# A change to a kernel

A Trainium2 kernel in Tile. Each change is traced through the code before it is run; then its result is given, and at the end why.

## The inputs

From the reference program:

~~~python
D_MODEL = 1024
BATCH = 1
SEQ = 2048
DEPTH = 1
N_MIXERS = 4
EXPAND = 2
EXP_WIDTH = EXPAND * D_MODEL
CHUNK = 128
GM_HEADS = 8
GM_HEAD_DIM = EXP_WIDTH // GM_HEADS
CONV_WIDTH = 31
SHORT_CONV_WIDTH = 3
POOL_WINDOWS = (2, 4, 8, 16)
POOL_GROUP = EXP_WIDTH // len(POOL_WINDOWS)
EPS = 1e-6
N_GM = (DEPTH + 3) // N_MIXERS
N_CV = (DEPTH + 2) // N_MIXERS
N_SC = (DEPTH + 1) // N_MIXERS
N_PL = DEPTH // N_MIXERS
kernel_name = "hybrid_interleaved_conv_pool_gmlp_encoder"
_first_inputs = setup_inputs
_narrow_inputs = setup_inputs
~~~

The reference program's inputs, by name, type and shape:

~~~text
x: float32 [1, 2048, 1024]
c: float32 [1, 1024]
norm_g: float32 [1, 1024]
ada_w: float32 [1, 1024, 3072]
ada_b: float32 [1, 3072]
gm_w_in: float32 [1, 1024, 6144]
gm_ln_g: float32 [1, 2048]
gm_ln_b: float32 [1, 2048]
gm_sp_w: float32 [1, 8, 128, 128]
gm_sp_b: float32 [1, 8, 128]
gm_w_out: float32 [1, 2048, 1024]
cv_w_in: float32 [0, 1024, 6144]
cv_dw_w: float32 [0, 31, 2048]
cv_dw_b: float32 [0, 2048]
cv_ln_g: float32 [0, 2048]
cv_ln_b: float32 [0, 2048]
cv_w_out: float32 [0, 2048, 1024]
sc_w_in: float32 [0, 1024, 8192]
sc_conv_w: float32 [0, 3, 2048]
sc_w_out: float32 [0, 2048, 1024]
pl_w_in: float32 [0, 1024, 4096]
pl_w: float32 [0, 4, 512, 512]
pl_b: float32 [0, 4, 512]
pl_scale: float32 [0, 2048]
pl_w_out: float32 [0, 2048, 1024]
final_g: float32 [1024]
~~~

## The kernel

This version passes the check below. Lines that stand in the diff are not repeated here, as marked.

~~~python
from contextlib import ExitStack
import concourse.bass as bass
import concourse.tile as tile
from concourse import mybir
from concourse.masks import make_identity
from concourse._compat import with_exitstack
F32 = mybir.dt.float32
F32R = mybir.dt.float32r
BF16 = mybir.dt.bfloat16
AF = mybir.ActivationFunctionType
ALU = mybir.AluOpType
PSUM = bass.MemoryType.PSUM
DRAM = bass.MemoryType.DRAM
P = 128
EPS = 1e-6
@with_exitstack
def kernel_body(
    ctx: ExitStack,
    tc: tile.TileContext,
    x: bass.AP,
    c: bass.AP,
    norm_g: bass.AP,
    ada_w: bass.AP,
    ada_b: bass.AP,
    w_in: bass.AP,
    ln_g: bass.AP,
    ln_b: bass.AP,
    sp_w: bass.AP,
    sp_b: bass.AP,
    w_out: bass.AP,
    final_g: bass.AP,
    out: bass.AP,
):
    nc = tc.nc
    T, D = x.shape
    E = w_out.shape[0]
    H = sp_w.shape[0]
    NB = 2
    TB = T // NB
    HT = TB // 2
    NCH = TB // P
    KD = D // P
    KH = KD // 2
    KE = E // P
    FU = E // H
    FB = 512
    NDB = D // FB
    const = ctx.enter_context(tc.tile_pool(name="const", bufs=1))
    spool = ctx.enter_context(tc.tile_pool(name="spool", bufs=1))
# ... lines 50 to 55 stand in the diff
    dram = ctx.enter_context(tc.tile_pool(name="dram", bufs=1, space=DRAM))
    def acc_bank(name):
        return acc.tile([P, 512], F32, tag="acc", name=name)
    def aux_bank(name):
        return aux.tile([P, 512], F32, tag="aux", name=name)
    v_dram = [dram.tile([P, NCH, FU], F32, name=f"v_dram{j}") for j in range(H)]
    g_dram = [[dram.tile([P, TB], F32, name=f"g_dram{b}_{e}") for e in range(KE)] for b in range(NB)]
    h_dram = [dram.tile([P, TB], F32, name=f"h_dram{k}") for k in range(KD)]
    gate_dram = dram.tile([1, D], F32, name="gate_dram")
    addt_dram = dram.tile([P, KE, P], F32, name="addt_dram")
    ident = const.tile([P, P], F32, name="ident")
    make_identity(nc, ident)
    ones = const.tile([P, P], F32, name="ones")
    nc.vector.memset(ones, 1.0)
    mhalf = const.tile([P, NCH], F32, name="mhalf")
    nc.vector.memset(mhalf, -0.5)
    mscale = const.tile([P, KD], F32, name="mscale")
    mshift = const.tile([P, KD], F32, name="mshift")
    c_act = const.tile([P, KD], F32, name="c_act")
    lncols = const.tile([P, 2 * KE], F32, name="lncols")
    R_LG, R_LB = 0, KE
    spT = const.tile([P, H, P], F32, name="spT")
    wq = {
        "v": w_in[:, E:2 * E].rearrange("(k p) f -> p k f", p=P),
        "u": w_in[:, 0:E].rearrange("(k p) f -> p k f", p=P),
        "z": w_in[:, 2 * E:3 * E].rearrange("(k p) f -> p k f", p=P),
    }
    ada_v = ada_w.rearrange("(k p) n -> p k n", p=P)
    def rstd_of(ss, n, name):
        r = small.tile([P, n], F32, tag="rstd", name=name)
        m = small.tile([P, n], F32, tag="rstd_in", name=name + "_m")
        nc.vector.tensor_scalar(m, ss, 1.0 / D, EPS, op0=ALU.mult, op1=ALU.add)
        nc.gpsimd.tensor_tensor(r, m, mhalf[:, :n], op=ALU.pow)
        return r
    def normalize_x(pool, xt, name):
        sq = pool.tile([P, D], BF16, tag="sq", name=f"sq_{name}", bufs=1)
        ss = small.tile([P, 1], F32, tag="ss", name=f"ss_{name}")
        nc.scalar.activation(sq, xt, AF.Square, accum_out=ss)
        r = rstd_of(ss, 1, f"r_{name}")
        nc.vector.tensor_scalar(xt, xt, r, None, op0=ALU.mult)
    def split(hi, lo, src):
        nc.scalar.activation(hi, src, AF.Copy)
        nc.vector.tensor_tensor(lo, src, hi.bitcast(F32), op=ALU.subtract)
    def split_w(src, name, shape=(P, KH, P)):
        hi = whp.tile(list(shape), F32R, tag="hi", name=f"hi_{name}")
        lo = wlp.tile(list(shape), F32R, tag="lo", name=f"lo_{name}")
        split(hi, lo, src)
        return hi, lo
    def mm3(ps, sh, sl, mh, ml, first, last):
# ... lines 105 to 141 stand in the diff
                nc.vector.tensor_scalar(a, aw[:, :, k, :], c_act[:, k:k + 1], None, op0=ALU.mult)
            else:
                nc.vector.scalar_tensor_tensor(
                    a, aw[:, :, k, :], c_act[:, k:k + 1], a, op0=ALU.mult, op1=ALU.add
                )
        pm = aux_bank(f"pm_{j}")
        for s in range(2):
            for i in range(2):
                nc.tensor.matmul(
                    pm[:, s:s + 1], lhsT=am[:, i, s, :], rhs=ones[:, 0:1],
# ... lines 152 to 206 stand in the diff
            nc.sync.dma_start(raw, wq[self.kind][:, :, self.j * FU:(self.j + 1) * FU])
            self.b11, self.b12 = raw[:, 0:KH, 0:P], raw[:, 0:KH, P:FU]
            self.b21, self.b22 = raw[:, KH:KD, 0:P], raw[:, KH:KD, P:FU]
        def prod(self, i, w, name):
# ... lines 211 to 232 stand in the diff
            nc.vector.tensor_tensor(self.b11, self.b22, self.b11, op=ALU.subtract)
            self.ps5 = self.prod(S1, w, "p5")
        def p6(self):
            n = self.name
            w = split_w(self.b11, f"t2_{n}")
# ... lines 238 to 244 stand in the diff
            w = split_w(self.b22, f"b22_{self.name}")
            ps = self.prod(S4, w, "p3")
            self.c12 = self.tile("c12")
            self.add(ps, self.u4, self.c12)
            self.finish(self.c12)
        def p7(self):
            w = split_w(self.b12, f"t3_{self.name}")
            ps = self.prod(S3, w, "p7")
            self.add(ps, self.u4)
            self.finish(self.u4)
            self.add(ps, self.u2)
        def p4(self):
            w = split_w(self.b11, f"t4_{self.name}")
# ... lines 258 to 284 stand in the diff
        for ch in range(NCH):
            nc.vector.tensor_scalar(
# ... lines 287 to 293 stand in the diff
        for m in range(2):
            for f in range(2):
                cb = 2 * u.j + f
                pm = aux_bank(f"pmix_{u.name}_{m}_{f}")
                for i in range(NCH // 2):
                    nc.tensor.matmul(
                        pm[:, i * P:(i + 1) * P],
# ... lines 301 to 330 stand in the diff
        )
        ps = aux_bank(f"ps_sp_{g}")
        for i in range(4):
            nc.tensor.transpose(ps[:, i * P:(i + 1) * P], sp_sb[:, i, :], ident)
        nc.vector.tensor_copy(
            spT[:, 4 * g:4 * g + 4, :], ps.rearrange("p (h q) -> p h q", q=P)
        )
        ps = aux_bank(f"ps_rs_{g}")
        nc.tensor.matmul(ps, lhsT=ones, rhs=spT[:, 4 * g:4 * g + 4, :], start=True, stop=True)
        at = vp.tile([P, 4, 2, P], F32, tag="v", name=f"addt_{g}")
        for i in range(4):
            for f in range(2):
                cb = (4 * g + i) * 2 + f
                nc.vector.scalar_tensor_tensor(
                    at[:, i, f, :], ps[:, i * P:(i + 1) * P],
                    lncols[:, R_LB + cb:R_LB + cb + 1], spb[:, i, :],
                    op0=ALU.mult, op1=ALU.add,
                )
        nc.sync.dma_start(
            addt_dram[:, 8 * g:8 * g + 8, :], at.rearrange("p h f q -> p (h f) q")
        )
    def prepare_gate():
        gm = vp.tile([P, D], F32, tag="v", name="gm")
        for k2 in range(KD // 2):
            gw = wraw.tile([P, 2, D], F32, tag="raw", name=f"gw_{k2}")
            nc.sync.dma_start(gw, ada_v[:, 2 * k2:2 * k2 + 2, 2 * D:3 * D])
            for i in range(2):
                k = 2 * k2 + i
                if k == 0:
                    nc.vector.tensor_scalar(gm, gw[:, 0, :], c_act[:, 0:1], None, op0=ALU.mult)
                else:
                    nc.vector.scalar_tensor_tensor(
                        gm, gw[:, i, :], c_act[:, k:k + 1], gm, op0=ALU.mult, op1=ALU.add
                    )
        grow = vp.tile([P, D], F32, tag="v", name="grow")
        nc.sync.dma_start(grow[0:1, :], ada_b[:, 2 * D:3 * D])
        for b in range(NDB):
            ps = aux_bank(f"ps_gate_{b}")
            sl = slice(b * FB, (b + 1) * FB)
            nc.tensor.matmul(ps, lhsT=ones, rhs=gm[:, sl], start=True, stop=True)
            nc.vector.tensor_tensor(grow[0:1, sl], ps[0:1, :], grow[0:1, sl], op=ALU.add)
        nc.sync.dma_start(gate_dram, grow[0:1, :])
    def prepare_h(tp):
        xt = vp.tile([P, 2, D], F32, tag="v", name=f"x_1_{tp}")
# ... lines 375 to 384 stand in the diff
                    nc.tensor.transpose(
                        ps[:, (2 * kk + i) * P:(2 * kk + i + 1) * P],
                        xt[:, i, k * P:(k + 1) * P], ident,
# ... lines 388 to 450 stand in the diff
            fg = op.tile([P, D], F32, name=f"fg_{b}")
            nc.sync.dma_start(fg, final_g.rearrange("(o d) -> o d", o=1).broadcast_to([P, D]))
            for q in range(2):
                po = {}
                for ch in range(HT // P):
                    for db in range(NDB):
                        n = f"po_{b}_{q}_{ch}_{db}"
                        po[ch, db] = acc_bank(n) if len(po) < 6 else aux_bank(n)
                for e in range(KE):
# ... lines 460 to 469 stand in the diff
                        for db in range(NDB)
                    ]
                    for ch in range(HT // P):
                        cs = slice(ch * P, (ch + 1) * P)
                        for db in range(NDB):
# ... lines 475 to 491 stand in the diff
                    ss = small.tile([P, 1], F32, tag="ss", name=f"ssy_{b}_{q}_{ch}")
                    nc.scalar.activation(sq, y, AF.Square, accum_out=ss)
                    r = rstd_of(ss, 1, f"ry_{b}_{q}_{ch}")
                    nc.vector.scalar_tensor_tensor(y, y, r, fg, op0=ALU.mult, op1=ALU.mult)
                    nc.sync.dma_start(out[t0:t0 + P, :], y)
_INS = [
    "x", "c", "norm_g", "ada_w", "ada_b", "gm_w_in", "gm_ln_g", "gm_ln_b",
    "gm_sp_w", "gm_sp_b", "gm_w_out", "final_g",
]
def kernel(**inputs):
    import numpy as _np
    import concourse.bacc as _bacc
    import concourse.tile as _tile
    from concourse import mybir as _mybir
    from concourse.bass_utils import run_bass_kernel_spmd as _run
    nc = _bacc.Bacc("TRN2", target_bir_lowering=False, num_devices=1)
    arrays, args = {}, []
    for name in _INS:
        a = _np.asarray(inputs[name])
        if name in ("x", "ada_w", "gm_w_in", "gm_sp_w", "gm_sp_b", "gm_w_out"):
            a = a.reshape(a.shape[1:])
        a = _np.ascontiguousarray(a)
        arrays[f"in_{name}_dram"] = a
        args.append(
            nc.dram_tensor(
                f"in_{name}_dram", a.shape, _mybir.dt.from_np(a.dtype), kind="ExternalInput"
            ).ap()
        )
    shape = arrays["in_x_dram"].shape
    args.append(
        nc.dram_tensor("out_dram", shape, _mybir.dt.float32, kind="ExternalOutput").ap()
    )
    with _tile.TileContext(nc) as tc:
        kernel_body(tc, *args)
    r = _run(nc, [arrays], core_ids=[0])
    return r.results[0]["out_dram"].reshape((1, *shape))
~~~

## The check

Each version is built for the chip and then run in the instruction-level simulator with its race detector on. The run must end, and the outputs must be finite and agree with the reference within bounds. A version can fail by a data race, a semaphore race, a deadlock, NaN or inf, wrong values, a read of memory that it has not written, or a refusal by the build. The simulator fills memory that was never written with NaN and refuses most reads of bytes that still belong to an earlier tile. Tile gives a tile its slot at its first write; tiles of one tag take their slots in the order in which the code first writes them, while other ready work may be reordered; a deadlock over slots is found when the kernel is built.

## Change 1, to the kernel above

~~~diff
--- before.py
+++ after.py
@@ -50,6 +50,7 @@
     wraw = ctx.enter_context(tc.tile_pool(name="wraw", bufs=2))
     whp = ctx.enter_context(tc.tile_pool(name="whp", bufs=4))
     wlp = ctx.enter_context(tc.tile_pool(name="wlp", bufs=4))
+    cp = ctx.enter_context(tc.tile_pool(name="cp", bufs=14))
     small = ctx.enter_context(tc.tile_pool(name="small", bufs=2))
     acc = ctx.enter_context(tc.tile_pool(name="acc", bufs=6, space=PSUM))
     aux = ctx.enter_context(tc.tile_pool(name="aux", bufs=2, space=PSUM))
@@ -105,37 +106,31 @@
         nc.tensor.matmul(ps, lhsT=sh, rhs=mh, start=first, stop=False)
         nc.tensor.matmul(ps, lhsT=sh, rhs=ml, start=False, stop=False)
         nc.tensor.matmul(ps, lhsT=sl, rhs=mh, start=False, stop=last)
+    def c_tile(name, shape=(P, HT), dt=F32):
+        return cp.tile(list(shape), dt, tag="c", name=name)
     A11, A12, A22, S1, S2, S3, S4 = range(7)
-    def build_s(pool, b, k, lo_half, hi_half):
-        a11, a21 = lo_half[:, 0:HT], lo_half[:, HT:TB]
-        a12, a22 = hi_half[:, 0:HT], hi_half[:, HT:TB]
-        res = {}
-        def put(i, src):
-            hi = spool.tile([P, HT], F32R, tag=f"sh{i}_{k}", name=f"sh_{b}_{i}_{k}")
-            lo = spool.tile([P, HT], F32R, tag=f"sl{i}_{k}", name=f"sl_{b}_{i}_{k}")
-            split(hi, lo, src)
-            res[i] = (hi, lo)
-        def comb(i, p, q, op):
-            t = pool.tile([P, HT], F32, tag="st", name=f"st_{b}_{i}_{k}", bufs=3)
-            nc.vector.tensor_tensor(t, p, q, op=op)
-            put(i, t)
-            return t
-        put(A11, a11)
-        s1 = comb(S1, a21, a22, ALU.add)
-        s2 = comb(S2, s1, a11, ALU.subtract)
-        comb(S4, a12, s2, ALU.subtract)
-        put(A12, a12)
-        comb(S3, a11, a21, ALU.subtract)
-        put(A22, a22)
-        return res
+    S = [[None] * KH for _ in range(7)]
+    def s_slot(i, k, part, dt, name, shape=(P, HT)):
+        return spool.tile(list(shape), dt, tag=f"s{part}{i}_{k}", name=name)
+    def put(b, i, k, src):
+        hi = s_slot(i, k, "h", F32R, f"sh_{b}_{i}_{k}")
+        lo = s_slot(i, k, "l", F32R, f"sl_{b}_{i}_{k}")
+        split(hi, lo, src)
+        S[i][k] = (hi, lo)
+    def comb(b, i, k, p, q, op):
+        t = c_tile(f"st_{b}_{i}_{k}")
+        nc.vector.tensor_tensor(t, p, q, op=op)
+        put(b, i, k, t)
+        return t
     R_C, R_G, R_SH, R_SC, NR = 0, KD, 2 * KD, 3 * KD, 4 * KD
+    NF = 6
     def mod_load(j):
         aw = wraw.tile([P, 2, KD, P], F32, tag="raw", name=f"aw_{j}")
         for s in range(2):
             nc.sync.dma_start(aw[:, s], ada_v[:, :, s * D + j * P:s * D + (j + 1) * P])
         return aw
-    def mod_block(pool, cols, j, aw):
-        am = pool.tile([P, 2, 2, P], F32, tag="am", name=f"am_{j}", bufs=2)
+    def mod_block(cols, j, aw):
+        am = s_slot(A22, j % KH, "hl"[j // KH], F32, f"am_{j}", (P, 2, 2, P))
         for k in range(KD):
             a = am[:, k % 2]
             if k < 2:
@@ -152,55 +147,55 @@
                     start=i == 0, stop=i == 1,
                 )
         nc.vector.tensor_tensor(
-            mshift[:, j:j + 1], pm[:, 0:1], cols[:, R_SH + j:R_SH + j + 1], op=ALU.add
-        )
-        nc.vector.tensor_tensor(
             mscale[:, j:j + 1], pm[:, 1:2], cols[:, R_SC + j:R_SC + j + 1], op=ALU.add
         )
         nc.vector.tensor_scalar(
             mscale[:, j:j + 1], mscale[:, j:j + 1], 1.0, cols[:, R_G + j:R_G + j + 1],
             op0=ALU.add, op1=ALU.mult,
         )
-    S = [None] * KH
-    with tc.tile_pool(name="start", bufs=1) as st:
-        rows = st.tile([P, P], F32, tag="rows", name="rows")
-        nc.sync.dma_start(rows[R_C:R_C + KD, :], c.rearrange("o (k p) -> (o k) p", p=P))
-        nc.sync.dma_start(rows[R_G:R_G + KD, :], norm_g.rearrange("o (k p) -> (o k) p", p=P))
-        nc.sync.dma_start(
-            rows[R_SH:R_SH + 2 * KD, :], ada_b[:, 0:2 * D].rearrange("o (k p) -> (o k) p", p=P)
-        )
-        cols = st.tile([P, NR], F32, name="cols")
-        ps_r = aux_bank("ps_rows")
-        nc.tensor.transpose(ps_r[:, :NR], rows[:NR, :], ident[:NR, :NR])
-        nc.scalar.activation(c_act, ps_r[:, R_C:R_C + KD], AF.Silu)
-        nc.vector.tensor_copy(cols, ps_r[:, :NR])
-        aw0 = mod_load(0)
-        xnT = st.tile([P, KD, TB], F32, name="xnT")
-        for ch in range(NCH):
-            xt = st.tile([P, D], F32, tag="x", name=f"x_0_{ch}", bufs=2)
-            nc.sync.dma_start(xt, x[ch * P:(ch + 1) * P, :])
-            normalize_x(st, xt, f"0_{ch}")
-            for g in range(KD // 4):
-                ps = acc_bank(f"psx_{ch}_{g}")
-                for i in range(4):
-                    k = 4 * g + i
-                    nc.tensor.transpose(ps[:, i * P:(i + 1) * P], xt[:, k * P:(k + 1) * P], ident)
-                nc.scalar.activation(
-                    xnT[:, 4 * g:4 * g + 4, ch * P:(ch + 1) * P],
-                    ps.rearrange("p (i t) -> p i t", t=P), AF.Copy,
-                )
-        for k in range(KH):
-            for kk in (k, k + KH):
-                mod_block(st, cols, kk, aw0 if kk == 0 else mod_load(kk))
-                nc.vector.tensor_scalar(
-                    xnT[:, kk], xnT[:, kk], mscale[:, kk:kk + 1], mshift[:, kk:kk + 1],
-                    op0=ALU.mult, op1=ALU.add,
-                )
-            S[k] = build_s(st, 0, k, xnT[:, k], xnT[:, k + KH])
+        nc.vector.tensor_tensor(
+            mshift[:, j:j + 1], pm[:, 0:1], cols[:, R_SH + j:R_SH + j + 1], op=ALU.add
+        )
+    def modulate(out, src, k):
+        nc.scalar.activation(
+            out, src, AF.Identity, bias=mshift[:, k:k + 1], scale=mscale[:, k:k + 1]
+        )
+    def load_half(pool, m):
+        tiles = []
+        for ch in range(HT // P):
+            xt = pool.tile([P, D], F32, tag="x", name=f"x_{m}_{ch}", bufs=4)
+            t0 = m * HT + ch * P
+            nc.sync.dma_start(xt, x[t0:t0 + P, :])
+            tiles.append(xt)
+        return tiles
+    def transpose_half(tiles, m, k, bank):
+        ps = bank(f"psx_{m}_{k}")
+        for ch, xt in enumerate(tiles):
+            nc.tensor.transpose(ps[:, ch * P:(ch + 1) * P], xt[:, k * P:(k + 1) * P], ident)
+        return ps
+    def first_load(k):
+        src = w_in[k * P:(k + 1) * P, E:E + NF * FU].rearrange("p (j f) -> p j f", f=FU)
+        pieces = []
+        for i, (j0, j1) in enumerate(((0, 4), (4, NF))):
+            raw = s_slot(S1 if k < KH else S2, k % KH, "hl"[i], F32, f"wf_{k}_{i}", (P, j1 - j0, P))
+            nc.sync.dma_start(raw, src[:, j0:j1, 0:P])
+            pieces.append(raw)
+        return pieces
+    def first_split(k, pieces):
+        ws = []
+        for i, raw in enumerate(pieces):
+            n = raw.shape[1]
+            hi = whp.tile([P, n, P], F32R, tag="hi", name=f"hi_wf_{k}_{i}")
+            lo = wlp.tile([P, n, P], F32R, tag="lo", name=f"lo_wf_{k}_{i}")
+            nc.scalar.activation(hi, raw, AF.Copy)
+            nc.gpsimd.tensor_tensor(lo, raw, hi.bitcast(F32), op=ALU.subtract)
+            ws += [(hi[:, j, :], lo[:, j, :]) for j in range(n)]
+        return ws
     class Unit:
         def __init__(self, b, kind, j):
             self.b, self.kind, self.j = b, kind, j
             self.name = f"{b}_{kind}_{j}"
+            self.c11 = self.u2 = None
             self.func = AF.Silu if kind == "z" else AF.Gelu_apprx_tanh
         def load(self):
             raw = wraw.tile([P, KD, FU], F32, tag="raw", name=f"raw_{self.name}")
@@ -211,22 +206,22 @@
             hi, lo = w
             ps = acc_bank(f"{name}_{self.name}")
             for k in range(KH):
-                mm3(ps, hi[:, k, :], lo[:, k, :], *S[k][i], k == 0, k == KH - 1)
+                mm3(ps, hi[:, k, :], lo[:, k, :], *S[i][k], k == 0, k == KH - 1)
             return ps
         def tile(self, name):
-            return cp.tile([P, HT], F32, tag="c", name=f"{name}_{self.name}")
+            return c_tile(f"{name}_{self.name}")
         def finish(self, t):
             nc.scalar.activation(t, t, self.func)
         def add(self, ps, t, out=None):
             nc.vector.tensor_tensor(t if out is None else out, ps, t, op=ALU.add)
-        def p1(self):
-            n = self.name
-            self.load()
-            w = split_w(self.b11, f"b11_{n}")
-            nc.vector.tensor_tensor(self.b11, self.b12, self.b11, op=ALU.subtract)
-            ps = self.prod(A11, w, "p1")
+        def p1(self, ps=None):
+            if ps is None:
+                w = split_w(self.b11, f"b11_{self.name}")
+                ps = self.prod(A11, w, "p1")
             self.c1 = self.tile("c1")
             nc.scalar.activation(self.c1, ps, AF.Copy)
+        def t1(self):
+            nc.vector.tensor_tensor(self.b11, self.b12, self.b11, op=ALU.subtract)
         def p5(self):
             n = self.name
             w = split_w(self.b11, f"t1_{n}")
@@ -238,7 +233,11 @@
             nc.vector.tensor_tensor(self.b11, self.b21, self.b11, op=ALU.subtract)
             nc.vector.tensor_tensor(self.b12, self.b22, self.b12, op=ALU.subtract)
             ps = self.prod(S2, w, "p6")
-            self.u2, self.u4 = self.tile("u2"), self.tile("u4")
+            if self.c11 is None:
+                self.u2 = self.tile("u2")
+            else:
+                self.u2 = self.c1
+            self.u4 = self.tile("u4")
             self.add(ps, self.c1, self.u2)
             self.add(self.ps5, self.u2, self.u4)
         def p3(self):
@@ -258,27 +257,28 @@
             ps = self.prod(A22, w, "p4")
             self.add(ps, self.u2)
             self.finish(self.u2)
-        def p2(self):
-            w = split_w(self.b21, f"b21_{self.name}")
-            ps = self.prod(A12, w, "p2")
-            self.add(ps, self.c1)
-            self.finish(self.c1)
-            self.c = [[self.c1, self.c12], [self.u2, self.u4]]
-    def after_v(u, stats):
-        for cp2 in range(NCH // 2):
-            cm = u.c[cp2 // 2]
-            ps = aux_bank(f"psv_{u.name}_{cp2}")
-            for i in range(2):
-                c0 = ((cp2 % 2) * 2 + i) * P
-                for f in range(2):
-                    nc.tensor.transpose(
-                        ps[:, (2 * i + f) * P:(2 * i + f + 1) * P], cm[f][:, c0:c0 + P], ident
-                    )
-            vt = two.tile([P, 2, FU], F32, tag="two", name=f"vt_{u.name}_{cp2}")
-            nc.scalar.activation(vt, ps.rearrange("p (i f) -> p i f", f=FU), AF.Copy)
-            for i in range(2):
-                nc.vector.bn_stats(stats[:, 2 * cp2 + i, u.j, :], vt[:, i, :])
-            nc.sync.dma_start(v_dram[u.j][:, 2 * cp2:2 * cp2 + 2, :], vt)
+        def p2(self, ps=None):
+            if ps is None:
+                w = split_w(self.b21, f"b21_{self.name}")
+                ps = self.prod(A12, w, "p2")
+            self.c11 = self.tile("c11") if self.u2 is None else self.c1
+            self.add(ps, self.c1, self.c11)
+            self.finish(self.c11)
+        def parts(self):
+            return {(0, 0): self.c11, (0, 1): self.c12, (1, 0): self.u2, (1, 1): self.u4}
+    def after_v(u, m, f, ct, stats):
+        n = f"{u.name}_{m}_{f}"
+        ps = aux_bank(f"psv_{n}")
+        for i in range(HT // P):
+            nc.tensor.transpose(ps[:, i * P:(i + 1) * P], ct[:, i * P:(i + 1) * P], ident)
+        vt = c_tile(f"vt_{n}", (P, HT // P, P))
+        nc.scalar.activation(vt, ps.rearrange("p (i f) -> p i f", f=P), AF.Copy)
+        c0 = m * (HT // P)
+        for i in range(HT // P):
+            nc.vector.bn_stats(stats[:, c0 + i, 2 * u.j + f, :], vt[:, i, :])
+        nc.sync.dma_start(
+            v_dram[u.j][:, c0:c0 + HT // P, f * P:(f + 1) * P], vt
+        )
     def load_v(b, j, mv, lr):
         vt = vp.tile([P, NCH, FU], F32, tag="v", name=f"vn_{b}_{j}")
         nc.sync.dma_start(vt, v_dram[j])
@@ -287,7 +287,7 @@
                 vt[:, ch, :], vt[:, ch, :], mv[:, ch, 0:1], lr[:, ch:ch + 1],
                 op0=ALU.subtract, op1=ALU.mult,
             )
-        at = two.tile([P, 2, P], F32, tag="at", name=f"at_{b}_{j}", bufs=2)
+        at = vp.tile([P, 2, P], F32, tag="at", name=f"at_{b}_{j}")
         nc.sync.dma_start(at, addt_dram[:, 2 * j:2 * j + 2, :])
         return vt, at
     def after_u(u, vt, at):
@@ -301,30 +301,30 @@
                         lhsT=vt[:, m * (NCH // 2) + i, f * P:(f + 1) * P], rhs=spT[:, u.j, :],
                         start=True, stop=True,
                     )
-                t = two.tile([P, NCH // 2, P], F32, tag="two", name=f"t_{u.name}_{m}_{f}")
+                t = c_tile(f"t_{u.name}_{m}_{f}", (P, NCH // 2, P))
                 nc.vector.scalar_tensor_tensor(
                     t, pm.rearrange("p (n t) -> p n t", t=P), lncols[:, R_LG + cb:R_LG + cb + 1],
                     at[:, f:f + 1, :].broadcast_to([P, NCH // 2, P]), op0=ALU.mult, op1=ALU.add,
                 )
-                ct = u.c[m][f]
+                ct = u.parts()[m, f]
                 nc.vector.tensor_tensor(ct, ct, t.rearrange("p n t -> p (n t)"), op=ALU.mult)
     def after_z(u, uu):
         for f in range(2):
             for m in range(2):
-                ct = u.c[m][f]
-                nc.vector.tensor_tensor(ct, uu.c[m][f], ct, op=ALU.mult)
+                ct = u.parts()[m, f]
+                nc.vector.tensor_tensor(ct, uu.parts()[m, f], ct, op=ALU.mult)
                 nc.sync.dma_start(g_dram[u.b][2 * u.j + f][:, m * HT:(m + 1) * HT], ct)
     def prepare_ln():
-        lrows = two.tile([P, P], F32, tag="two", name="lrows")
+        lrows = c_tile("lrows", (P, P))
         nc.sync.dma_start(lrows[0:KE, :], ln_g.rearrange("o (k p) -> (o k) p", p=P))
         nc.sync.dma_start(lrows[KE:2 * KE, :], ln_b.rearrange("o (k p) -> (o k) p", p=P))
         ps = aux_bank("ps_lrows")
         nc.tensor.transpose(ps[:, :2 * KE], lrows[:2 * KE, :], ident[:2 * KE, :2 * KE])
         nc.vector.tensor_copy(lncols, ps[:, :2 * KE])
     def prepare_spatial(g):
-        sp_sb = two.tile([P, 4, P], F32, tag="two", name=f"sp_sb_{g}")
+        sp_sb = c_tile(f"sp_sb_{g}", (P, 4, P))
         nc.sync.dma_start(sp_sb, sp_w[4 * g:4 * g + 4].rearrange("h p q -> p h q"))
-        spb = two.tile([P, 4, P], F32, tag="two", name=f"spb_{g}")
+        spb = c_tile(f"spb_{g}", (P, 4, P))
         nc.sync.dma_start(
             spb,
             sp_b[4 * g:4 * g + 4].rearrange("(o h) p -> o h p", o=1).broadcast_to([P, 4, P]),
@@ -375,10 +375,10 @@
         t0 = TB + tp * 2 * P
         nc.sync.dma_start(xt, x[t0:t0 + 2 * P, :].rearrange("(i p) d -> p i d", p=P))
         for i in range(2):
-            normalize_x(two, xt[:, i, :], f"1_{tp}_{i}")
+            normalize_x(vp, xt[:, i, :], f"1_{tp}_{i}")
         for k2 in range(KD // 2):
             ps = aux_bank(f"psh_{tp}_{k2}")
-            ht = two.tile([P, 2, 2 * P], F32, tag="two", name=f"ht_{tp}_{k2}")
+            ht = c_tile(f"ht_{tp}_{k2}", (P, 2, 2 * P))
             for kk in range(2):
                 k = 2 * k2 + kk
                 for i in range(2):
@@ -388,63 +388,147 @@
                     )
             for kk in range(2):
                 k = 2 * k2 + kk
-                nc.scalar.activation(
-                    ht[:, kk, :], ps[:, 2 * kk * P:2 * (kk + 1) * P], AF.Identity,
-                    bias=mshift[:, k:k + 1], scale=mscale[:, k:k + 1],
+                modulate(ht[:, kk, :], ps[:, 2 * kk * P:2 * (kk + 1) * P], k)
+                nc.sync.dma_start(h_dram[k][:, tp * 2 * P:(tp + 1) * 2 * P], ht[:, kk, :])
+    stats = const.tile([P, NCH, KE, 6], F32, name="stats")
+    mv = const.tile([P, NCH, 2], F32, name="mv")
+    lm = const.tile([P, NCH], F32, name="lm")
+    lr = const.tile([P, NCH], F32, name="lr")
+    def layer_norm():
+        for ch in range(NCH):
+            nc.vector.bn_aggr(mv[:, ch, :], stats[:, ch])
+        nc.vector.tensor_scalar(lm, mv[:, :, 1], EPS, None, op0=ALU.add)
+        nc.gpsimd.tensor_tensor(lr, lm, mhalf, op=ALU.pow)
+    for b in range(NB):
+        units = [Unit(b, "v", j) for j in range(H)]
+        for j in range(H):
+            units += [Unit(b, "u", j), Unit(b, "z", j)]
+        done = set()
+        def after_c11(u):
+            after_v(u, 0, 0, u.c11, stats)
+            done.add((u.j, 0, 0))
+        if b == 0:
+            with tc.tile_pool(name="start", bufs=1) as st:
+                rows = st.tile([P, P], F32, name="rows")
+                nc.sync.dma_start(rows[R_C:R_C + KD, :], c.rearrange("o (k p) -> (o k) p", p=P))
+                nc.sync.dma_start(
+                    rows[R_G:R_G + KD, :], norm_g.rearrange("o (k p) -> (o k) p", p=P)
                 )
-                nc.sync.dma_start(h_dram[k][:, tp * 2 * P:(tp + 1) * 2 * P], ht[:, kk, :])
-    for b in range(NB):
-        with tc.tile_pool(name=f"cp{b}", bufs=14) as cp, \
-                tc.tile_pool(name=f"vp{b}", bufs=2) as vp, \
-                tc.tile_pool(name=f"two{b}", bufs=3) as two:
-            stats = small.tile([P, NCH, H, 6], F32, tag="stats", name=f"stats_{b}", bufs=1)
-            mv = small.tile([P, NCH, 2], F32, tag="mv", name=f"mv_{b}", bufs=1)
-            lm = small.tile([P, NCH], F32, tag="lm", name=f"lm_{b}", bufs=1)
-            lr = small.tile([P, NCH], F32, tag="lr", name=f"lr_{b}", bufs=1)
-            heads = {}
-            def layer_norm():
-                for ch in range(NCH):
-                    nc.vector.bn_aggr(mv[:, ch, :], stats[:, ch])
-                nc.vector.tensor_scalar(lm, mv[:, :, 1], EPS, None, op0=ALU.add)
-                nc.gpsimd.tensor_tensor(lr, lm, mhalf, op=ALU.pow)
-            units = [Unit(b, "v", j) for j in range(H)]
-            for j in range(H):
-                units += [Unit(b, "u", j), Unit(b, "z", j)]
-            def after(i):
-                u = units[i]
-                if u.kind == "v":
-                    after_v(u, stats)
-                    if b == 0:
-                        if u.j == 0:
-                            prepare_ln()
-                        elif u.j < 3:
-                            prepare_spatial(u.j - 1)
-                        elif u.j < 7:
-                            prepare_h(u.j - 3)
-                        else:
-                            prepare_gate()
-                    if u.j == H - 1:
-                        layer_norm()
-                        heads[0] = load_v(b, 0, mv, lr)
-                elif u.kind == "u":
-                    after_u(u, *heads.pop(u.j))
-                    if u.j + 1 < H:
-                        heads[u.j + 1] = load_v(b, u.j + 1, mv, lr)
+                nc.sync.dma_start(
+                    rows[R_SH:R_SH + 2 * KD, :],
+                    ada_b[:, 0:2 * D].rearrange("o (k p) -> (o k) p", p=P),
+                )
+                cols = st.tile([P, NR], F32, name="cols")
+                ps_r = aux_bank("ps_rows")
+                nc.tensor.transpose(ps_r[:, :NR], rows[:NR, :], ident[:NR, :NR])
+                nc.scalar.activation(c_act, ps_r[:, R_C:R_C + KD], AF.Silu)
+                nc.vector.tensor_copy(cols, ps_r[:, :NR])
+                aw = mod_load(0)
+                xh = load_half(st, 0)
+                wf = first_load(0)
+                mod_block(cols, 0, aw)
+                for ch, xt in enumerate(xh):
+                    normalize_x(st, xt, f"0_{ch}")
+                a1, first = [], []
+                for k in range(KD):
+                    ps = transpose_half(xh, 0, k, acc_bank if k < 5 else aux_bank)
+                    t = s_slot(S4, k % KH, "hl"[k // KH], F32, f"a1_{k}")
+                    nc.scalar.activation(t, ps, AF.Copy)
+                    a1.append(t)
+                x2 = load_half(st, 1)
+                for ch, xt in enumerate(x2):
+                    normalize_x(st, xt, f"0_{4 + ch}")
+                for k in range(KD):
+                    if k:
+                        mod_block(cols, k, aw)
+                    if k + 1 < KD:
+                        aw = mod_load(k + 1)
+                    modulate(a1[k], a1[k], k)
+                    i = A11 if k < KH else A12
+                    put(0, i, k % KH, a1[k])
+                    ws = first_split(k, wf)
+                    if k + 1 < KD:
+                        wf = first_load(k + 1)
+                    for j in range(NF):
+                        if k % KH == 0:
+                            if k:
+                                units[j].p1(first[j])
+                                first[j] = acc_bank(f"p2_{j}")
+                            else:
+                                first.append(acc_bank(f"p1_{j}"))
+                        mm3(
+                            first[j], *ws[j], *S[i][k % KH], k % KH == 0, k % KH == KH - 1
+                        )
+                for j in range(NF):
+                    units[j].p2(first[j])
+                    if j:
+                        after_c11(units[j - 1])
+                a2 = {}
+                for k in range(KH):
+                    for kk in (k, k + KH):
+                        ps = transpose_half(x2, 1, kk, aux_bank)
+                        a2[kk] = s_slot(S3, k, "hl"[kk // KH], F32, f"a2_{kk}")
+                        modulate(a2[kk], ps, kk)
+                    put(0, A22, k, a2[k + KH])
+                for u in units[NF:H]:
+                    u.load()
+                    u.p1()
+                    u.t1()
+                    u.p2()
+                after_c11(units[NF - 1])
+                s1 = [comb(0, S1, k, a2[k], a2[k + KH], ALU.add) for k in range(KH)]
+                s2 = [comb(0, S2, k, s1[k], a1[k], ALU.subtract) for k in range(KH)]
+                for k in range(KH):
+                    comb(0, S4, k, a1[k + KH], s2[k], ALU.subtract)
+                for k in range(KH):
+                    comb(0, S3, k, a1[k], a2[k], ALU.subtract)
+        scope = ExitStack()
+        vp = scope.enter_context(tc.tile_pool(name=f"vp{b}", bufs=2))
+        heads = {}
+        def after(i):
+            u = units[i]
+            if u.kind == "v":
+                for (m, f), ct in u.parts().items():
+                    if (u.j, m, f) not in done:
+                        after_v(u, m, f, ct, stats)
+                if b == 0:
+                    if u.j == 0:
+                        prepare_ln()
+                    elif u.j < 3:
+                        prepare_spatial(u.j - 1)
+                    elif u.j < 7:
+                        prepare_h(u.j - 3)
+                    else:
+                        prepare_gate()
+                if u.j == H - 1:
+                    layer_norm()
+                    heads[0] = load_v(b, 0, mv, lr)
+            elif u.kind == "u":
+                after_u(u, *heads.pop(u.j))
+                if u.j + 1 < H:
+                    heads[u.j + 1] = load_v(b, u.j + 1, mv, lr)
                 else:
-                    after_z(u, units[i - 1])
-            for i in range(len(units) + 1):
-                u = units[i] if i < len(units) else None
-                if u:
-                    u.p1()
-                    u.p5()
-                    u.p6()
-                    u.p3()
-                if i:
-                    after(i - 1)
-                if u:
-                    u.p7()
-                    u.p4()
-                    u.p2()
+                    scope.close()
+            else:
+                after_z(u, units[i - 1])
+        for i, u in enumerate(units):
+            if u.c11 is None:
+                u.load()
+                u.p1()
+                u.t1()
+            elif u.j < NF:
+                u.load()
+                u.t1()
+            u.p5()
+            u.p6()
+            u.p3()
+            if i:
+                after(i - 1)
+            u.p7()
+            u.p4()
+            if u.c11 is None:
+                u.p2()
+        after(len(units) - 1)
         with tc.tile_pool(name=f"out{b}", bufs=1) as op:
             gate = op.tile([P, D], F32, name=f"gate_{b}")
             nc.sync.dma_start(gate, gate_dram.broadcast_to([P, D]))
@@ -460,10 +544,10 @@
                     n = f"{b}_{q}_{e}"
                     wr = op.tile([P, D], F32, tag="wr", name=f"wr_{n}", bufs=2)
                     nc.sync.dma_start(wr, w_out[e * P:(e + 1) * P, :])
-                    gr = op.tile([P, HT], F32, tag="gr", name=f"gr_{n}", bufs=3)
+                    gr = c_tile(f"gr_{n}")
                     nc.sync.dma_start(gr, g_dram[b][e][:, q * HT:(q + 1) * HT])
-                    gh = op.tile([P, HT], F32R, tag="gh", name=f"gh_{n}", bufs=2)
-                    gl = op.tile([P, HT], F32R, tag="gl", name=f"gl_{n}", bufs=2)
+                    gh = c_tile(f"gh_{n}", dt=F32R)
+                    gl = c_tile(f"gl_{n}", dt=F32R)
                     split(gh, gl, gr)
                     ws = [
                         split_w(wr[:, db * FB:(db + 1) * FB], f"o{db}_{n}", (P, FB))
@@ -475,17 +559,26 @@
                             mm3(po[ch, db], gh[:, cs], gl[:, cs], *ws[db], e == 0, e == KE - 1)
                     if b + 1 < NB and e % 8 == 3:
                         k = 2 * q + e // 8
-                        at = wraw.tile([P, 2, TB], F32, tag="raw", name=f"a_{k}")
+                        at = wraw.tile([P, 2, 2, HT], F32, tag="raw", name=f"a_{k}")
                         for i in range(2):
-                            nc.sync.dma_start(at[:, i, :], h_dram[k + i * KH])
-                        S[k] = build_s(op, 1, k, at[:, 0, :], at[:, 1, :])
+                            nc.sync.dma_start(
+                                at[:, i].rearrange("p m t -> p (m t)"), h_dram[k + i * KH]
+                            )
+                        a11, a21, a12, a22 = at[:, 0, 0], at[:, 0, 1], at[:, 1, 0], at[:, 1, 1]
+                        put(1, A11, k, a11)
+                        s1 = comb(1, S1, k, a21, a22, ALU.add)
+                        s2 = comb(1, S2, k, s1, a11, ALU.subtract)
+                        comb(1, S4, k, a12, s2, ALU.subtract)
+                        put(1, A12, k, a12)
+                        comb(1, S3, k, a11, a21, ALU.subtract)
+                        put(1, A22, k, a22)
                 for ch in range(HT // P):
                     t0 = b * TB + q * HT + ch * P
-                    y = op.tile([P, D], F32, tag="y", name=f"y_{b}_{q}_{ch}", bufs=3)
+                    y = op.tile([P, D], F32, tag="y", name=f"y_{b}_{q}_{ch}", bufs=2)
                     nc.sync.dma_start(y, x[t0:t0 + P, :])
                     for db in range(NDB):
                         sl = slice(db * FB, (db + 1) * FB)
-                        t = op.tile([P, FB], F32, tag="yt", name=f"yt_{b}_{q}_{ch}_{db}", bufs=2)
+                        t = c_tile(f"yt_{b}_{q}_{ch}_{db}")
                         nc.vector.tensor_tensor(t, po[ch, db], gate[:, sl], op=ALU.mult)
                         nc.vector.tensor_tensor(y[:, sl], y[:, sl], t, op=ALU.add)
                     sq = op.tile([P, D], BF16, tag="sq", name=f"sqy_{b}_{q}_{ch}")
~~~

### Trace

1. Hunks in order.
 - New pool `cp`, `bufs=14`, alive for the whole kernel, holds tag "c".
 - `build_s` becomes `s_slot`/`put`/`comb`: tags `s{h,l}{i}_{k}`, one buffer each; `comb` scratch is now tag "c".
 - `mod_block`: `am` goes into A22's slots.
 - The start block is replaced by `modulate`, `load_half`, `transpose_half`, `first_load` (S1/S2 slots) and `first_split` (GpSimd subtract).
 - `Unit`: `S[i][k]`, split `p1`/`t1`, optional `ps`, new `c11`, `u2` may alias `c1`.
 - `after_v` works per quarter; `vt`, `t`, `lrows`, `sp_sb`, `spb` and `ht` move to "c"; `at` and `sq` move to `vp`.
 - The main loop has a new start for b == 0, a `done` set, and a `scope` for `vp`.
 - Output: `gr`, `gh`, `gl` and `yt` move to "c"; `y` drops to 2 buffers; `at` is 4-D.

2. Sizes. E=2048, H=8, TB=1024, HT=512, NCH=8, KD=8, KH=4, KE=16, FU=256. A "c" tile is 512×4 = 2048 B. Do the pools fit?
 - const: 512+512+32·4+128+4096+3072+64+32+32 = 8576.
 - spool: 56×2048 = 114688. wraw: 2×8192 = 16384. whp and wlp: 16384. cp: 28672. small: about 192. The sum is 184896.
 - out: 4096+4096+8192+8192+2048 = 26624, giving 211520. The Trainium skill's SBUF page gives about 208 KiB usable, so about 1,300 B remain.
 - `start` (4×4096+2048+512+128 = 19072) and `vp` (16384+2048+2048 = 20480) are smaller and are not open at the same time as `out`.
 
 Space closes on these lines.

3. PSUM in the start block. `transpose_half` uses five acc banks and then aux, each emptied by its Copy into `a1`. At k=0 `first` takes six acc banks p1_0..p1_5. At k=4 `units[j].p1(first[j])` copies the bank out, then `first[j] = acc_bank(f"p2_{j}")` follows. One bank is released per bank requested, so six suffice. Each group keeps its own bank, with `k % KH == 0` as its start flag, so no other group's first matmul clears it.

4. Do the borrowed S slots return in time for `wf` and `am`? `wf_k` occupies S1/S2 slots until `first_split` reads it; the first S1/S2 `put` follows the whole k loop. `am` in the A22 slots is last read by the `pm` matmuls, before `put(0, A22, k, ...)`. Both close by code order. The operands are legal too: `nc.gpsimd.tensor_tensor(lo, raw, hi.bitcast(F32), ...)` touches SBUF only, and GpSimd has no PSUM operand there.

5. Modulation order. For k=0 `mod_block(cols, 0, aw)` runs before the loop; for k≥1 it runs before `modulate(a1[k], a1[k], k)`. `mscale[:, k]` and `mshift[:, k]` are therefore written before their first read. The `a2` modulates come after all eight blocks.

6. Count "c" slots through the start block. `p1` makes `c1` for units 0..5: 6 live. `p2` makes a separate `c11`, because `self.u2 is None`. `after_c11` covers units 0..4 inside the loop and unit 5 later, each with a transient `vt`. Those six `c11` tiles have no later reader: `if (u.j, m, f) not in done` skips them. They are released.
 The six `c1` tiles stay live: `p6` reads them with `self.u2 = self.c1`.
 Units 6 and 7 run `load; p1; t1; p2`, adding c1_6, c11_6, c1_7 and c11_7. `after_c11` is not called for them, so (6,0,0) and (7,0,0) are not in `done`, and their `c11` waits for `after(6)` and `after(7)`. Live when `comb` begins: 6+2+2 = 10 of 14.

7. Do the `comb` lists fit in the four slots left? `s1 = [comb(0, S1, k, ...) for k in range(KH)]` first writes four "c" tiles: 10+4 = 14, full. The next first write of the tag is `s2[0]`, whose instruction is `tensor_tensor(t, s1[0], a1[0], subtract)`. It needs a free slot for `t`.
 - s1[0] is not free: this very instruction reads it. s1[1..3] wait for s2[1..3], later in tag order.
 - c1_0..c1_7 wait for `p6` and what follows, c11_6/c11_7 for `after_v` in `after(6)` and `after(7)`, behind later "c" tiles. c1_0's chain also ends in later work: `after_v(units[0])` needs a later "c" tile for its `vt`, and `p6` needs a later one for `u4`.
 
 No slot can be freed before `s2[0]` is written. Reordering ready work does not help, since first writes of one tag follow code order. The cycle is closed.

8. Is there another stop of the same kind? Tag "raw" has two buffers. The eight `aw` tiles have been consumed by `mod_block`. `for u in units[NF:H]: u.load()` fills both with raw_0_v_6 and raw_0_v_7. Their `b11..b22` views are read by `p5`, `p6`, `p3`, `p7`, `p4` only when the main loop reaches units 6 and 7.
 The main loop starts at unit 0: `c11` is set and `u.j < NF`, so `u.load()` asks for a third "raw" tile. Unit 6's `p5` takes "hi"/"lo" tiles that come after unit 0's t1, t2, … in tag order, and those read raw_0_v_0. A second cycle, independent of the first.

9. A third place: `comb(0, S4, k, ...)` puts its hi part into tag `sh6_k`, where a1[k] sits for k<4 (`s_slot(S4, k % KH, "hl"[k // KH], ...)`). a1[k] is still read by `comb(0, S3, k, a1[k], a2[k], ...)`, printed after the S4 loop. That split must wait for the S3 subtract, which needs a "c" slot while four S4 scratch tiles hold theirs. With ten long-lived tiles this too would lock, although step 7 stops the build earlier.

10. Remaining places, briefly. In the output loop, `gr`, `gh`, `gl` and the comb scratch keep few tiles live out of 14, as all units are finished by then. The 4-D `at` is [2,2,512] F32 = 8192 B, equal to the old size. `scope.close()` follows the last `after_u`, the last reader of `vp` tiles. None of these adds a fault.

11. Weighing. The slot cycle at `s2[0]` (14 of 14 "c" slots held) and the cycle on "raw" (two of two held by units 6 and 7) hold on every schedule, and both are found when the kernel is built. No race or wrong value can come before them, and the space total fits. The forecast is a deadlock over tile slots.

Verdict before the run: it deadlocks (chance of passing: 4 in 100).

### Result

The version deadlocked.

~~~text
DeadlockException: Deadlock detected!
Tile raw_0_v_0_1110 (needed by I-1111, InstDMACopy from kernel.py::202) is waiting for a slot of tag 'raw' of pool 'wraw' (bufs=2); all of that tag's slots are held by raw_0_v_6_914, raw_0_v_7_956.
Tile st_0_4_0_1034 (needed by I-1035, InstTensorTensor from kernel.py::122) is waiting for a slot of tag 'c' of pool 'cp' (bufs=14); all of that tag's slots are held by c11_0_v_6_953, c11_0_v_7_995, c1_0_v_0_570, c1_0_v_1_576, c1_0_v_2_582, c1_0_v_3_588, c1_0_v_4_594, c1_0_v_5_600, c1_0_v_6_933, c1_0_v_7_975, st_0_3_0_1010, st_0_3_1_1016, st_0_3_2_1022, st_0_3_3_1028.
If the tiles on a line above must be live at the same time, raise bufs= for their tag or give some of them another tag.
  line 617, in kernel: with _tile.TileContext(nc) as tc:
~~~

## Trying a fix

Step 7 found the "c" line: ten long-lived tiles and four st_0_3 tiles block st_0_4_0. Step 8 found the "raw" line: raw_0_v_6 and raw_0_v_7 block raw_0_v_0. Step 9's S4-before-S3 order is the same slip and is mended too.

~~~diff
--- before.py
+++ after.py
@@ -474,13 +474,12 @@
                     u.load()
                     u.p1()
-                    u.t1()
                     u.p2()
+                    after_c11(u)
                 after_c11(units[NF - 1])
-                s1 = [comb(0, S1, k, a2[k], a2[k + KH], ALU.add) for k in range(KH)]
-                s2 = [comb(0, S2, k, s1[k], a1[k], ALU.subtract) for k in range(KH)]
                 for k in range(KH):
-                    comb(0, S4, k, a1[k + KH], s2[k], ALU.subtract)
-                for k in range(KH):
+                    s1 = comb(0, S1, k, a2[k], a2[k + KH], ALU.add)
+                    s2 = comb(0, S2, k, s1, a1[k], ALU.subtract)
                     comb(0, S3, k, a1[k], a2[k], ALU.subtract)
+                    comb(0, S4, k, a1[k + KH], s2, ALU.subtract)
         scope = ExitStack()
         vp = scope.enter_context(tc.tile_pool(name=f"vp{b}", bufs=2))
@@ -517,5 +516,5 @@
                 u.p1()
                 u.t1()
-            elif u.j < NF:
+            else:
                 u.load()
                 u.t1()
~~~

Units 6 and 7 release "raw" after `p2` and load again before `t1`. Draining their `c11` leaves eight "c" tiles; one k adds four scratch tiles, and S3 reads a1[k] before S4 takes its slot. At `after(0)` twelve stay live: eight `c1`, two `u4`, two `c12`. That leaves room for `vt`. No pool grows. The remaining risk is a fault in the main loop or the output part that the early deadlock hid. Chance of passing: 86 in 100.

The patched version passed the check.

The pass confirms that both cycles are gone and that none behind them stops the build; values and races passed in the simulator, and the patched version was not run on a chip. The patch cures the fault. It gives up the kept early load of units 6 and 7, which are loaded twice, and the pass-by-pass `comb` order. The extra `after_c11(u)` and the S3-before-S4 order were not tested alone.

## Why change 1 failed

The deciding rule is the check's: first writes of one tag follow code order, so the build locks where each tile that holds a slot of a full tag needs, for its release, something that waits for that tag's next first write. Before the change, `comb` scratch had its own tag "st" with `bufs=3` and was made one k at a time, and `p1` called `load` just before that unit's own products.

On a chip. The build stops while the instructions are being ordered, so no program exists and nothing reaches a chip.

The trace in hindsight. The forecast was right by the right cause. Step 7 decided it, and its count of 14 held slots is the message's own list, with index 4 of `st_0_4_0` being S2. Step 8's second cycle is the message's other line. The patched version has neither.

Step 9's conditional lock does not appear in the message, and no run tested it: the patched version changed that order together with the rest. The failing build said nothing of the PSUM and modulation checks of steps 3 and 5; the patched version leaves those lines alone, and its pass agrees with them. The trace did not count the main loop; the patched version passes it with `bufs=14`. By the count made for the fix, `c11` of units 6 and 7, if still held, would make fourteen live tiles at `after(0)`; the trace did not count that place.

To carry over. When a change moves scratch into a shared tag or starts some units early, count the tiles that must stay live at each new first write, in code order, and check that units holding preloaded buffers run before others that load under the same tag, leave those others a free slot, or release their buffers and load again.
